# A change to a kernel

A Trainium2 kernel in raw Bass. Each change is traced through the code before it is run; then its result is given, and at the end why.

## The inputs

From the reference program:

~~~python
D_MODEL = 2048
BATCH = 1
SEQ = 256
DEPTH = 1
NUM_MIXERS = 2
N_GLA_LAYERS = (DEPTH + NUM_MIXERS - 1) // NUM_MIXERS
N_GDN_LAYERS = DEPTH // NUM_MIXERS
EPS = 1e-6
CHUNK = 64
PLE_DIM = 256
D_FF = ((8 * D_MODEL + 3 * 256 - 1) // (3 * 256)) * 256
GLA_HEADS = 4
GLA_DK = D_MODEL // (2 * GLA_HEADS)
GLA_DV = D_MODEL // GLA_HEADS
GLA_KEY_DIM = GLA_HEADS * GLA_DK
GLA_VAL_DIM = GLA_HEADS * GLA_DV
GLA_GATE_RANK = 16
GLA_GATE_NORM = 16.0
GLA_PROJ = 2 * GLA_KEY_DIM + 2 * GLA_VAL_DIM + 2 * GLA_GATE_RANK
GDN_QK_HEADS = D_MODEL // 128
GDN_V_HEADS = 2 * GDN_QK_HEADS
GDN_DK = 128
GDN_DV = 128
GDN_KEY_DIM = GDN_QK_HEADS * GDN_DK
GDN_VAL_DIM = GDN_V_HEADS * GDN_DV
GDN_CONV_DIM = 2 * GDN_KEY_DIM + GDN_VAL_DIM
CONV_W = 5
GDN_PROJ = GDN_CONV_DIM + GDN_VAL_DIM + 4 * GDN_V_HEADS
MLSTM_HEADS = 8
MLSTM_WIDTH = D_MODEL
MLSTM_HEAD_DIM = MLSTM_WIDTH // MLSTM_HEADS
QK_CONV_WIDTH = 4
POOL_GROUPS = 4
POOL_WIDTH = D_MODEL // 2
POOL_WINDOWS = (2, 4, 8, 16)
def setup_inputs(seed=0):
    out = dict(first_inputs(seed))
    for name, value in second_inputs(seed + 1).items():
        if name != "x":
            out[name + "_2"] = value
    return out
def setup_inputs(seed=0):
    import zlib
    import numpy as np
    out = dict(_drawn_inputs(seed))
    spreads = {}
    factors = {'ple_norm': 5.636, 'mlstm_i_bias_2': 64.0, 'qk_conv_b_2': 8.0, 'mlstm_norm_w_2': 3.043}
    for name, (base, spread) in spreads.items():
        noise = np.random.default_rng([zlib.crc32(name.encode()), seed]).standard_normal(out[name].shape)
        drawn = base * np.exp(spread * noise) if base else spread * noise
        out[name] = jnp.asarray(drawn.astype(out[name].dtype))
    for name, factor in factors.items():
        out[name] = (out[name] * factor).astype(out[name].dtype)
    return out
~~~

## The kernel

This version passes the check below. Parts that the changes do not touch are left out, as marked.

~~~python
from contextlib import ExitStack
import concourse.bass as bass
from concourse import mybir
F32 = mybir.dt.float32
F32R = mybir.dt.float32r
BF16 = mybir.dt.bfloat16
I8 = mybir.dt.int8
ACT = mybir.ActivationFunctionType
ALU = mybir.AluOpType
AX = mybir.AxisListType
P = 128
T = 256
D = 2048
EPS = 1e-6
DFF = 5632
HF = 256
NC = 512
RAW_SLOTS = 8
HL_SLOTS = 4
LAG = 3
# ... lines 21 to 26 stand in the diff
TOTALS = T - 4
KF, QB, QF, KB = range(4)
MH, MD = 8, 256
VW = 258
POOL_WINDOWS = (2, 4, 8, 16)
GAIN_ROWS = 16
VEC = {"mixer_norm": (0, GAIN_ROWS)}
_at = GAIN_ROWS
for _name, _rows in (("gla_out_norm", 4), ("ffn_norm", 16), ("ple_norm", 16),
                     ("final_norm", 16), ("norm_pre", 16), ("pool_scale", 8), ("mlstm_norm", 16)):
    VEC[_name] = (_at, _rows)
    _at += _rows
VEC_ROWS = _at
class Job:
    def __init__(self, name, n, granules, width=NC, per_granule=1):
# ... lines 42 to 45 left out
def plan():
    full = granules(16)
    jobs = [
        Job("lr", 1, granules(16, 16), 2 * RANK), Job("qk", 4, full), Job("v", 4, full), Job("og", 4, full),
        Job("wo", 4, full),
        Job("f1", 12, full, NC, 2), Job("f1o", 4, granules(24)),
        Job("f2", 10, full, NC, 2), Job("f2o", 4, granules(20)),
# ... lines 53 to 55 left out
        Job("oz", 8, full, NC, 2), Job("gb", 4, full), Job("ga", 4, full),
# ... lines 57 to 68 left out
    for name, n, split in (
            ("x", 4, 1), ("lr0", 1, 0), ("lr", 1, 0), ("qk", 4, 0), ("vec", 1, 0), ("o", 4, 0), ("y", 4, 1),
# ... lines 71 to 78 left out
def build(nc, x, p, mixer_norm, gla_w_in, gla_w_gate_up, gla_b_gate, gla_out_norm, gla_w_out,
# ... lines 80 to 83 left out
    JOBS, J = plan()
# ... lines 85 to 88 left out
    qkv_at = 5 * D + 2 * MH
    SRC = {
        "lr": (gin, lambda n: 2 * GK + 2 * D), "qk": (gin, lambda n: n * NC),
        "v": (gin, lambda n: 2 * GK + n * NC), "og": (gin, lambda n: 2 * GK + D + n * NC),
        "wo": (rows(gla_w_out), lambda n: n * NC),
        "f1": (fin, lambda n: n * HF), "f1o": (fout[:, 0:24, :], lambda n: n * NC),
        "f2": (fin, lambda n: (n + 12) * HF), "f2o": (fout[:, 24:44, :], lambda n: n * NC),
        "pp": (rows(ple_w_proj), lambda n: n * NC), "pg": (rows(ple_w_gate), lambda n: n * NC),
        "ub": (win, lambda n: qkv_at + n * NC), "zb": (win, lambda n: qkv_at + 1024 + n * NC),
        "pool": None,
        "if": (win, lambda n: 5 * D), "qk2": (win, lambda n: n * NC),
        "v2": (win, lambda n: 2 * D + n * NC), "oz": (win, lambda n: 3 * D + n * MD),
        "gb": (win, lambda n: qkv_at + 2048 + D + n * NC), "ga": (win, lambda n: qkv_at + 2048 + n * NC),
        "pb": (rows(w_pool), lambda n: n * NC), "pm": (rows(w_mlstm), lambda n: n * NC),
        "out": (rows(w_out2), lambda n: n * NC),
    }
    SECOND_HALF = {"f1": DFF, "f2": DFF, "oz": D}
    ctx = ExitStack()
    with ctx:
        base = (nc.sbuf_base + 63) // 64 * 64
        used_to = [base]
        def at(name, shape, dt, offset):
            return nc.alloc_sbuf_tensor_at(name, shape, dt, offset=offset)
        def own(name, shape, dt, size):
            offset = used_to[0]
# ... lines 114 to 120 stand in the diff
        xb_hi, xb_at = own("xb_hi", [P, 16, T], F32R, 16384)
        xb_lo, _ = own("xb_lo", [P, 16, T], F32R, 16384)
        H, h_at = own("H", [P, 2, D], F32, 16384)
        ident, _ = own("ident", [P, P], F32, 512)
        vec, _ = own("vec", [P, VEC_ROWS], F32, 4 * VEC_ROWS)
        cbias, _ = own("cbias", [P, 32], F32, 128)
        cw, _ = own("cw", [P, P], F32, 512)
        ssq, _ = own("ssq", [P, 6, 2, 4], F32, 192)
        msq, _ = own("msq", [P, 8, 2], F32, 64)
        rstd, _ = own("rstd", [P, 8, 2], F32, 64)
        S2 = 6
        half, _ = own("half", [P, 16], F32, 64)
        hss, _ = own("hss", [P, 16], F32, 64)
        hms, _ = own("hms", [P, 16], F32, 64)
        hrs, _ = own("hrs", [P, 16], F32, 64)
        junk, _ = own("junk", [P, NC], BF16, 1024)
        ov = used_to[0]
        room = nc.sbuf_usable_end - ov
        V = at("V", [P, 2, D], F32, xb_at)
        low = at("low", [P, 2 * GH, 2 * T], F32, xb_at)
        G = at("G", [P, GH, 2, 2, T], F32, xb_at + 16384)
        vec_raw = at("vec_raw", [P, 3, P], F32, h_at)
        gain_raw = at("gain_raw", [GAIN_ROWS, P], F32, xb_at + 16384)
        junk2 = at("junk2", [P, NC], F32, xb_at)
        o = ov
        stage = at("stage", [P, 2, NC], F32, o); o += 4096
        gates_at = o
        gates = at("gates", [P, 2, NC], F32, o); o += 4096
        phase = o
        qkT = at("qkT", [P, 16, T], F32, o); o += 16384
        A_T = at("A_T", [P, 2, 4, P], F32, o); o += 4096
# ... lines 152 to 172 stand in the diff
        small = o + 8192
        o += 16384
        U = at("U", [P, 2, 1024], F32, o)
        ZB = at("ZB", [P, 2, 1024], F32, o + 8192)
        VA = at("VA", [P, 2, MH, VW], F32, o)
        GA = at("GA", [P, 2, D], F32, o); o += 2 * MH * VW * 4
        yb_hi = at("yb_hi", [P, 8, T], F32R, o)
        npw_bc = at("npw_bc", [P, D], F32, o); o += 8192
        yb_lo = at("yb_lo", [P, 8, T], F32R, o); o += 8192
        W = at("W", [P, 384], F32, o); o += 1536
        PT = at("PT", [P, 384], F32, o); o += 1536
        aR = at("aR", [MH, T], F32, o); o += 1024
# ... lines 185 to 203 left out
        OUT = at("OUT", [P, 2, D], F32, xb_at)
        acc = [[ctx.enter_context(nc.psum_tensor(f"acc{a}{b}", [P, NC], F32)) for b in range(2)]
               for a in range(2)]
        tp = [ctx.enter_context(nc.psum_tensor(f"tp{b}", [P, NC], F32)) for b in range(2)]
        mx = [ctx.enter_context(nc.psum_tensor(f"mx{b}", [P, NC], F32)) for b in range(2)]
        def sem(name):
            return ctx.enter_context(nc.semaphore(name))
        landed = [sem(f"landed{i}") for i in range(RAW_SLOTS)]
        hi_ready, lo_ready, consumed = sem("hi_ready"), sem("lo_ready"), sem("consumed")
        evac = [sem("evac0"), sem("evac1")]
        tp_ready = sem("tp_ready")
        tp_read = [sem("tp_read0"), sem("tp_read1")]
        xt_hi = sem("xt_hi")
        ms_ready, rstd_ready, squared = sem("ms_ready"), sem("rstd_ready"), sem("squared")
        loads = {k: sem(f"load_{k}") for k in (
            "ident", "gain", "vec", "masks", "diag", "wgu", "xagain", "p", "fn", "windows", "gbias",
            "npw", "out")}
        x_landed = [sem(f"x_landed{i}") for i in range(4)]
        act_self, dve_self = sem("act_self"), sem("dve_self")
# ... lines 223 to 228 stand in the diff
        tree_ready, decay_ready, totals_ready = sem("tree_ready"), sem("decay_ready"), sem("totals_ready")
        xq_ready, xk_ready, x_ready = sem("xq_ready"), sem("xk_ready"), sem("x_ready")
        keys_ready = sem("keys_ready")
        p_ready, a_ready = sem("p_ready"), sem("a_ready")
        ho_ms, ho_rstd = sem("ho_ms"), sem("ho_rstd")
        f_gate = sem("f_gate")
        sgp_ready, h_ready = sem("sgp_ready"), sem("h_ready")
        hf_ready = [sem("hf_ready0"), sem("hf_ready1")]
        s2_ready = sem("s2_ready")
        abs_ready, ln_ready, logf_ready, scan_ready, em_ready = (
            sem("abs_ready"), sem("ln_ready"), sem("logf_ready"), sem("scan_ready"), sem("em_ready"))
        qk2_ready = sem("qk2_ready")
        oz_sg, oz_prod = sem("oz_sg"), sem("oz_prod")
        s_ready, w_ready, wexp_ready, wmask_ready, pt_ready = (
            sem("s_ready"), sem("w_ready"), sem("wexp_ready"), sem("wmask_ready"), sem("pt_ready"))
        ya_ready = [sem("ya_ready0"), sem("ya_ready1")]
        merged_ready = [sem("merged_ready0"), sem("merged_ready1")]
        x2_ready, y_ready = sem("x2_ready"), sem("y_ready")
# ... lines 247 to 251 left out
        def cols(n, size=NC):
            return slice(n * size, (n + 1) * size) if isinstance(n, int) else bass.ds(n * size, size)
# ... lines 254 to 270 left out
        DEST = {"x": (xa_hi, xa_lo), "y": (xb_hi, xb_lo), "wo": (xa_hi, xa_lo), "f2o": (xb_hi, xb_lo),
                "pg": (xa_hi, xa_lo), "ub": (xb_hi, xb_lo), "ya": (xb_hi, xb_lo), "pm": (xa_hi, xa_lo),
                "pool": (yb_hi, yb_lo), "pt": (pT_hi, pT_lo), "f1": (hid_hi, hid_lo), "f2": (hid_hi, hid_lo)}
        def xt_part(job, part, k):
            src = {"f1o": "f1", "f2o": "f2", "lr": "x", "qk": "x", "v": "x", "og": "x", "wo": "y", "f1": "wo", "f2": "wo",
# ... lines 276 to 293 left out
        def block_totals(h, i, odd):
            if i == 0:
                per_block = G[:, h, :, :, :].rearrange("p z c t -> p (z c) t")
            else:
                per_block = totals[:, 4 * h:4 * h + 4, total_at(i):total_at(i) + (T >> i)]
# ... lines 299 to 315 left out
        def after_head(name, n):
            if (name, n) == ("og", 1):
                return GH - 1
# ... lines 319 to 327 left out
        SQ = {"x": 0, "gla": 4, "wo": 4 + 2 * GH, "f2o": 12 + 2 * GH, "pg": 20 + 2 * GH,
              "mlstm": 36 + 2 * GH, "out": 36 + 2 * GH + 2 * MH}
        X_BANKS = [acc[0][0], acc[0][1], mx[0], mx[1], acc[1][0], acc[1][1], tp[0], tp[1]]
        @block.sync
        def _(sp):
            sp.dma_start(ident[:, :], c_ident).then_inc(loads["ident"], 16)
            for n in range(4):
                sp.dma_start(H[:, :, cols(n)], x[0, :, cols(n)].rearrange("(t p) d -> p t d", p=P)) \
                    .then_inc(x_landed[n], 16)
            def load(job, n, j, ns):
# ... lines 338 to 340 left out
                if not (isinstance(g, int) and g < RAW_SLOTS):
                    sp.wait_ge(lo_ready, g - RAW_SLOTS + 1)
                dst = raw[:, slot, 0:kc * job.w].rearrange("p (k n) -> p k n", k=kc)
                if job.name == "pool":
                    sp.dma_start(dst, pool_w[0, n, k0 * P:(k0 + 1) * P, :].rearrange("(k p) c -> p k c", p=P)) \
                        .then_inc(landed[slot], 16)
                    return
                src, first = SRC[job.name]
                if job.dmas == 2:
                    for a in range(2):
                        c = first(n) + a * SECOND_HALF[job.name]
                        sp.dma_start(dst[:, :, a * HF:(a + 1) * HF],
                                     src[:, k0:k0 + kc, bass.ds(c, HF)]).then_inc(landed[slot], 16)
                else:
                    sp.dma_start(dst, src[:, k0:k0 + kc, bass.ds(first(n), job.w)]) \
# ... lines 356 to 364 stand in the diff
                    sp.dma_start(diag2[:, :], c_diag).then_inc(loads["diag"], 16)
                if j == 7:
                    sp.wait_ge(squared, SQ["x"] + 4)
                    sp.wait_ge(squared_too, 4)
                    sp.wait_ge(x_turned, 8)
                    sp.dma_start(vec_raw[:, 0, :], conv_w[0].rearrange("w (f p) -> (w f) p", p=P)) \
                        .then_inc(loads["vec"], 16)
                    at_row = GAIN_ROWS
                    for ap in (gla_out_norm, ffn_norm, ple_norm, final_norm, norm_pre, pool_scale, mlstm_norm):
                        flat = ap if len(ap.shape) == 1 else ap[0]
                        n = flat.shape[0] // P
                        sp.dma_start(vec_raw[at_row:at_row + n, 1, :], flat.rearrange("(f p) -> f p", p=P)) \
                            .then_inc(loads["vec"], 16)
                        at_row += n
                    sp.dma_start(vec_raw[0:32, 2, :], conv_b[0].rearrange("(f p) -> f p", p=P)) \
                        .then_inc(loads["vec"], 16)
            for job in JOBS:
                if job.name in LOOPED:
                    for j in range(job.G):
                        load(job, 0, j, 0)
                    with sp.Fori(0, loop_passes(job)) as i:
# ... lines 386 to 390 left out
                else:
                    for n in range(job.n):
                        for j in range(job.G):
                            load(job, n, j, n)
                            if (job.name, n) == ("qk", 0):
                                constants_after(j)
            for n in range(4):
                for t in range(2):
                    sp.wait_ge(y_ready, 2 * n + t + 1)
                    sp.dma_start(out[0, t * P:(t + 1) * P, cols(n)], OUT[:, t, cols(n)]) \
                        .then_inc(loads["out"], 16)
            sp.wait_ge(loads["out"], 16 * 8)
# ... lines 403 to 409 stand in the diff
                nc.gpsimd.tensor_tensor(rstd[:, i, :], msq[:, i, :], half[:, 0:2], ALU.pow) \
                    .then_inc(rstd_ready, 1)
            def head_root(h):
                pool.wait_ge(ho_ms, h + 1)
                nc.gpsimd.tensor_tensor(hrs[:, 2 * h:2 * h + 2], hms[:, 2 * h:2 * h + 2], half[:, 0:2],
                                        ALU.pow).then_inc(ho_rstd, 1)
            inverse_root(0)
            for h in range(GH):
                head_root(h)
            inverse_root(1)
            inverse_root(2)
            for n in range(4):
# ... lines 422 to 428 left out
            pool.wait_ge(tp_ready, 2 * (J["pg"].r0 + 4))
# ... lines 430 to 443 left out
            pool.wait_ge(ho_ms, GH + 1)
# ... lines 445 to 447 left out
        def _(act):
            def split_hi(job, n, j, ns):
# ... lines 450 to 452 left out
                slot, hl = sg % RAW_SLOTS, sg % HL_SLOTS
                visit = n if job.name in LOOPED else (n * job.G + j) // RAW_SLOTS
                act.wait_ge(landed[slot], visit * (16 * job.dmas) + job.landed0[slot] + 16 * job.dmas)
                if not (isinstance(g, int) and g < HL_SLOTS):
                    act.wait_ge(consumed, g - HL_SLOTS + 1)
                nc.scalar.copy(w_hi[:, hl, 0:kc * job.w], raw[:, slot, 0:kc * job.w]).then_inc(hi_ready, 1)
            def xt_high(name, n, k_of, scale, full):
                r = J[name].r0 + n
                hi = DEST[name][0]
                for b in range(2):
                    act.wait_ge(tp_ready, 2 * r + b + 1)
                    k = k_of(b)
                    if scale is None:
                        ins = nc.scalar.copy(hi[:, bass.ds(k, full), :],
# ... lines 467 to 477 left out
            def evacuate(job, n, ns):
# ... lines 479 to 483 left out
                if name == "lr":
                    nc.scalar.copy(stage[0:2 * RANK, 0, 0:P], a[0][0:2 * RANK, 0:P]).then_inc(evac[0], 1)
                elif name in ("qk", "v", "qk2", "v2", "ub", "pp"):
                    w = job.w
                    scale = None if name == "pp" else rstd[:, 0 if name in ("qk", "v") else S2, 0:1]
                    dst = {"qk": stage, "qk2": stage, "v": V, "v2": VA, "ub": U, "pp": PPJ}[name]
                    src = a[0][:, 0:w]
                    if name in ("qk", "qk2"):
                        act.wait_ge(tp_ready, stage_free(job, n))
# ... lines 493 to 503 left out
                    if scale is None:
                        nc.scalar.copy(dst, src).then_inc(evac[0], 1)
# ... lines 506 to 550 left out
            def evacuate_transposed(job, n):
                name = job.name
                if name == "qk":
                    act.wait_ge(tp_ready, 2 * (job.r0 + n) + 1)
                    nc.scalar.activation(qkT[:, 4 * n:4 * n + 2, :],
                                         tp[0][:, :].rearrange("p (k t) -> p k t", k=2), ACT.Copy,
                                         scale=GDK ** -0.5 if n < 2 else 1.0).then_inc(tp_read[0], 1)
                elif name == "og":
                    for b in range(2):
                        act.wait_ge(tp_read[b], J["vec"].r0 + 1)
# ... lines 561 to 569 left out
            def qk2_silu(n):
                for b in range(2):
                    act.wait_ge(tp_read[b], J["qk2"].r0 + n + 1)
# ... lines 573 to 580 left out
            def decays(h):
                act.wait_ge(tree_ready, h // 2 + 1)
                own = G[:, h, :, :, :].rearrange("p z c t -> p (z c t)")
                nc.scalar.activation(own, own, ACT.Exp, scale=1.0 / GATE_NORM).then_inc(decay_ready, 1)
            def total_decays(h):
                act.wait_ge(tree_ready, 2 + len(LEVELS) - 2)
                own = totals[:, 4 * h:4 * h + 4, :].rearrange("p q b -> p (q b)")
                nc.scalar.activation(own, own, ACT.Exp, scale=1.0 / GATE_NORM).then_inc(totals_ready, 1)
            def gla_keys(h):
                if h:
                    act.wait_ge(p_ready, score(h, -1))
                else:
                    for b in range(2):
                        act.wait_ge(tp_read[b], J["qk"].r0 + 4)
                for a in (KF, KB):
                    ins = nc.scalar.copy(X[:, a, :, :], qkT[:, 8 + 2 * h:10 + 2 * h, :])
                ins.then_inc(xk_ready, 1)
            def gla_merge(h, i):
                act.wait_ge(x_ready, h * len(LEVELS) + i)
                for a, odd in ((KF, 0), (KB, 1)):
                    blocks = [ap.rearrange("p c (b two l) -> p c b two l", two=2, l=LEVELS[i])[:, :, :, odd, :]
                              for ap in (keys[:, :, :], X[:, a, :, :])]
                    ins = nc.scalar.copy(blocks[0], blocks[1])
                ins.then_inc(keys_ready, 1)
            def gla_squares(h):
                for t in range(2):
                    act.wait_ge(tp_ready, 2 * (J["o"].r0 + h) + t + 1)
                    squares(SQ["gla"] + 2 * h + t, hss[:, 2 * h + t:2 * h + t + 1], tp[t][:, :])
            def mlstm_squares(h):
                for t in range(2):
                    act.wait_ge(tp_read[t], J["num"].r0 + h + 1)
                    squares(SQ["mlstm"] + 2 * h + t, hss[:, 2 * h + t:2 * h + t + 1], VA[:, t, h, 0:MD])
            def after_split(job, n, j, ns):
# ... lines 614 to 616 left out
                if name == "qk" and n == 0 and j < 4:
                    squares(SQ["x"] + j, ssq[:, 0, 0, j:j + 1], H[:, 0, cols(j)])
                if name == "qk" and n == 2:
                    gk_exp_of(j)
                if name == "qk" and n == 3:
# ... lines 622 to 626 left out
                if name == "v" and n == 1 and j < GH - 1:
# ... lines 628 to 653 left out
                if pj is not None and pj.name == "pg" and j == 6:
                    for t in range(2):
                        act.wait_ge(hf_ready[t], pn + 1)
                        squares(SQ["pg"] + 4 * pn + 2 + t, ssq[:, 4, t, pn:pn + 1], H[:, t, cols(pn)])
                if name == "f2o" and n == 1 and j == JV(job, "") - 1:
                    xt_high("pt", 0, lambda b: b, None, 1)
                if pj is not None and j == JV(job, pj.name):
                    evacuate_transposed(pj, pn)
                if name == "qk" and n == 0 and j == 5:
                    act.wait_ge(rstd_ready, 1)
                    act.wait_ge(tp_ready, 2 * J["lr0"].r0 + 1)
                    nc.scalar.activation(stage[:, 0, P:P + 2 * RANK], tp[0][:, 0:2 * RANK], ACT.Copy,
                                         scale=rstd[:, 0, 0:1]).then_inc(tp_read[0], 1)
# ... lines 667 to 675 stand in the diff
                    act.wait_ge(act_self, 1)
                    nc.scalar.activation(lnf[:, :, :], lnf[:, :, :], ACT.Ln, bias=1.0).then_inc(ln_ready, 1)
                if name == "qk2" and n == 1 and j == 3:
                    act.wait_ge(scan_ready, 1)
                    nc.scalar.activation(emR[:, :], mR[:, :], ACT.Exp, scale=-1.0).then_inc(em_ready, 1)
                if name == "og" and n == 1 and j == LAG + 2:
                    act.wait_ge(p_ready, GH * (SCORES + 1))
                    act.wait_ge(xq_ready, GH)
                    act.wait_ge(xk_ready, GH)
                    act.dma_start(xagain[:, :, :], x[0].rearrange("(t p) d -> p t d", p=P)) \
                        .then_inc(loads["xagain"], 16)
                if name == "f2o" and n == 0 and j == job.G - 1:
                    for t in range(2):
                        act.wait_ge(evac[t], E(J["f2"], 9))
                    act.dma_start(p_tok[:, :, :], p[0, 0].rearrange("(t p) d -> p t d", p=P)) \
                        .then_inc(loads["p"], 16)
                if name == "pp" and n == 1:
                    act.wait_ge(consumed, done(J["f2o"], 3))
                    act.dma_start(fn_bc[:, :], final_norm.rearrange("(a d) -> a d", a=1)
                                  .broadcast_to([P, D])).then_inc(loads["fn"], 16)
                if name == "ub" and n == 0 and j == 7:
                    act.wait_ge(sgp_ready, 4)
                    act.dma_start(windows[:, :, :], c_windows.rearrange("p (g t) -> p g t", g=4)) \
                        .then_inc(loads["windows"], 16)
                    act.dma_start(gate_bias[:, 0:MH], i_bias.broadcast_to([P, MH])) \
                        .then_inc(loads["gbias"], 16)
                    act.dma_start(gate_bias[:, MH:2 * MH], f_bias.broadcast_to([P, MH])) \
                        .then_inc(loads["gbias"], 16)
                if name == "pm" and n == 0 and j == 0:
                    act.wait_ge(consumed, done(J["pb"], 3))
                    act.dma_start(npw_bc[:, :], norm_post.broadcast_to([P, D])).then_inc(loads["npw"], 16)
            act.dma_start(gain_raw[:, :], mixer_norm[0].rearrange("(f p) -> f p", p=P)).then_inc(loads["gain"], 16)
            act.wait_ge(gain_ready, 1)
            for i in range(8):
# ... lines 710 to 714 left out
                if i == 4:
                    split_hi(J["lr"], 0, 0, 0)
            for job in JOBS:
                def column_tile(n, ns):
                    for j in range(job.G):
                        if job.name != "lr":
# ... lines 721 to 733 left out
        def _(pe):
            def product(job, n, j, ns):
                g = gran(job, n, j)
                k0, kc = job.gr[j]
                hl = (job.g0 + ns * job.G + j) % HL_SLOTS
# ... lines 739 to 743 left out
                if ns == 0:
                    for r, b in needs(job, j):
                        pe.wait_ge(tp_read[b], r + 1)
                pe.wait_ge(lo_ready, g + 1)
                for kk in range(kc):
                    k = k0 + kk
                    if job.name == "lr" and k % 2 == 0:
                        pe.wait_ge(x_split, k // 2 + 1)
                    kx = 2 * n + k if job.name == "pool" else k
                    hi = w_hi[:, hl, kk * w:(kk + 1) * w]
# ... lines 754 to 756 left out
                    if job.name in ("lr", "if"):
# ... lines 758 to 772 left out
            def bank(r, b):
                if not isinstance(r, int) or r > 0:
                    pe.wait_ge(tp_read[b], r)
            def transpose_round(r, src_of, per_bank=2):
                for b in range(2):
# ... lines 778 to 782 left out
                    ins.then_inc(tp_ready, 1)
            def transposes(job, n):
                name = job.name
                if name not in ("lr", "qk", "og", "qk2", "pm", "wo", "f2o", "pg", "f1", "f2", "pool", "ub", "if"):
# ... lines 787 to 795 left out
                if name in ("lr", "if"):
                    r, w = J[name + "0"].r0, job.w
                    for t in range(2):
                        bank(r, t)
                        nc.tensor.transpose(tp[t][:, 0:w], stage[0:w, t, 0:P], ident[0:w, 0:w]) \
                            .then_inc(tp_ready, 1)
                elif name in ("qk", "qk2", "pm"):
                    transpose_round(r, lambda f, t: stage[:, t, f * P:(f + 1) * P])
                elif name in ("og", "wo", "f2o", "pg"):
                    transpose_round(r, lambda f, t: H[:, t, n * NC + f * P:n * NC + (f + 1) * P])
                elif name in ("f1", "f2", "pool"):
                    transpose_round(r, lambda f, t: stage[:, t, f * P:(f + 1) * P], 1)
                elif name == "ub":
                    pe.wait_ge(loads["windows"], 16)
                    for b in range(2):
# ... lines 811 to 818 left out
                        ins.then_inc(tp_ready, 1)
            def vectors():
                r = J["vec"].r0
                pe.wait_ge(loads["vec"], 16 * 9)
                bank(r, 0)
                nc.tensor.transpose(tp[0][:, 0:P], vec_raw[:, 0, :], ident[:, :])
                nc.tensor.transpose(tp[0][:, P:P + 32], vec_raw[0:32, 2, :], ident[0:32, 0:32]).then_inc(tp_ready, 1)
                bank(r, 1)
                nc.tensor.transpose(tp[1][:, 0:VEC_ROWS], vec_raw[0:VEC_ROWS, 1, :],
                                    ident[0:VEC_ROWS, 0:VEC_ROWS]).then_inc(tp_ready, 1)
            def lr_back():
                r = J["lr"].r0
                for z in range(2):
                    for t in range(2):
                        bank(r, t)
                    for t in range(2):
                        ins = nc.tensor.transpose(tp[z][0:RANK, t * P:(t + 1) * P],
                                                  stage[:, t, P + z * RANK:P + (z + 1) * RANK], ident[:, :])
                    ins.then_inc(tp_ready, 1)
            def gk_piece(i):
                h, z = i // 2, i % 2
# ... lines 840 to 851 stand in the diff
                if m < 2:
                    pe.wait_ge(gk_read, 2 * GH)
                else:
                    pe.wait_ge(a_ready, m - 1)
                return mx[m % 2]
            def gla_diagonal(h):
                if h == 0:
                    for b in range(2):
                        pe.wait_ge(tp_read[b], J["qk"].r0 + 4)
                to = score_bank(score(h, -1))
                for t in range(2):
                    s = slice(t * P, (t + 1) * P)
# ... lines 864 to 887 left out
            def gla_output(h):
# ... lines 889 to 891 left out
                for it in range(2):
# ... lines 893 to 896 left out
                    ins.then_inc(tp_ready, 1)
# ... lines 898 to 911 left out
            def mlstm_output(h):
# ... lines 913 to 919 left out
                nc.tensor.matmul(tp[0][:, 0:MD + 1], PT[:, 0:P], VA[:, 0, h, 0:MD + 1],
                                 start=True, stop=True).then_inc(tp_ready, 1)
                bank(r, 1)
                nc.tensor.matmul(tp[1][:, 0:MD + 1], PT[:, P:T], VA[:, 0, h, 0:MD + 1], start=True, stop=False)
                nc.tensor.matmul(tp[1][:, 0:MD + 1], PT[:, T:T + P], VA[:, 1, h, 0:MD + 1],
                                 start=False, stop=True).then_inc(tp_ready, 1)
            def mlstm_gates():
                r = J["if"].r0
                pe.wait_ge(logf_ready, 1)
                for b, src in ((0, gi[:, :, 0:MH]), (1, logf[:, :, :])):
# ... lines 930 to 932 left out
                    ins.then_inc(tp_ready, 1)
            def mlstm_columns():
                r = J["if"].r0 + 1
                pe.wait_ge(em_ready, 1)
                for b, src in ((0, bR), (1, emR)):
# ... lines 938 to 941 left out
                    ins.then_inc(tp_ready, 1)
            def after_granule(job, n, j, ns):
                name = job.name
                pj, pn = (job.prev, job.prev.n - 1 if job.prev else 0) if ns == 0 else (job, n - 1)
                if name == "qk" and n == 1:
# ... lines 947 to 964 left out
                if name == "f2o" and n == 1 and j == 2:
                    pe.wait_ge(loads["p"], 16)
                    transpose_round(J["pt"].r0, lambda f, t: p_tok[:, t, f * P:(f + 1) * P], 1)
                if name == "qk" and n == 0 and j == 6:
# ... lines 969 to 975 left out
            pe.wait_ge(loads["ident"], 16)
            pe.wait_ge(loads["gain"], 16)
# ... lines 978 to 1004 left out
        def _(dve):
# ... lines 1006 to 1010 left out
            def split_lo(job, n, j, ns):
# ... lines 1012 to 1014 left out
                slot, hl = sg % RAW_SLOTS, sg % HL_SLOTS
                dve.wait_ge(hi_ready, g + 1)
                nc.vector.tensor_tensor(w_lo[:, hl, 0:kc * job.w], raw[:, slot, 0:kc * job.w],
                                        w_hi[:, hl, 0:kc * job.w].bitcast(F32), ALU.subtract) \
                    .then_inc(lo_ready, 1)
            def xt_low(name, n, k_of, scale, full):
                hi, lo = DEST[name]
                for b in range(2):
                    dve.wait_ge(xt_hi, J[name].x0 + 2 * n + b + 1)
                    k = k_of(b)
                    if scale is None:
                        ins = nc.vector.tensor_tensor(
                            lo[:, bass.ds(k, full), :],
                            tp[b][:, 0:full * T].rearrange("p (k t) -> p k t", k=full),
                            hi[:, bass.ds(k, full), :].bitcast(F32), ALU.subtract)
                    else:
                        for f in range(full):
                            ins = nc.vector.scalar_tensor_tensor(
                                out=lo[:, k + f, :], in0=tp[b][:, f * T:(f + 1) * T], scalar=scale(k + f),
                                in1=hi[:, k + f, :].bitcast(F32), op0=ALU.mult, op1=ALU.subtract)
                    ins.then_inc(tp_read[b], 1)
            def mean_square(i, count):
                dve.wait_ge(squared, count)
                settle(nc.vector.tensor_reduce(msq[:, i, :], ssq[:, i, :, :], AX.X, ALU.add))
                nc.vector.tensor_scalar(msq[:, i, :], msq[:, i, :], 1.0 / D, EPS, ALU.mult, ALU.add) \
                    .then_inc(ms_ready, 1)
            def evacuate(job, n, ns):
# ... lines 1042 to 1046 left out
                if name == "lr":
                    dve.wait_ge(evac[0], E(job, 0))
                    nc.vector.tensor_copy(stage[0:2 * RANK, 1, 0:P], a[0][0:2 * RANK, P:T]).then_inc(evac[1], 1)
                elif name in ("qk", "v", "qk2", "v2", "ub", "pp"):
                    w = job.w
                    scale = None if name == "pp" else rstd[:, 0 if name in ("qk", "v") else S2, 1:2]
                    dst = {"qk": stage, "qk2": stage, "v": V, "v2": VA, "ub": U, "pp": PPJ}[name]
                    src = a[1][:, 0:w]
                    if name in ("qk", "qk2"):
                        dve.wait_ge(tp_ready, stage_free(job, n))
# ... lines 1057 to 1070 left out
                elif name in ("wo", "f1o", "f2o"):
                    if name == "wo":
                        dve.wait_ge(loads["xagain"], 16)
# ... lines 1074 to 1077 left out
                elif name in ("f1", "f2"):
                    dve.wait_ge(tp_ready, 2 * (job.r0 + n))
# ... lines 1080 to 1084 left out
                elif name == "pool":
                    for t in range(2):
                        dve.wait_ge(evac[t], E(J["zb"], 1))
                    dve.wait_ge(tp_ready, 2 * (job.r0 + n))
# ... lines 1089 to 1091 left out
                elif name == "if":
                    dve.wait_ge(tp_ready, 2 * J["if0"].r0)
# ... lines 1094 to 1096 left out
                elif name == "og":
                    for t in range(2):
                        dve.wait_ge(og_silu, 2 * n + t + 1)
                        dve.wait_ge(tp_read[t], J["o"].r0 + n + 1)
# ... lines 1101 to 1117 left out
                elif name == "pm":
# ... lines 1119 to 1121 left out
                    dve.wait_ge(tp_ready, 2 * (job.r0 + n))
# ... lines 1123 to 1126 left out
                elif name == "out":
                    dve.wait_ge(loads["npw"], 16)
# ... lines 1129 to 1132 left out
            def evacuate_transposed(job, n):
                name = job.name
                if name == "qk":
                    dve.wait_ge(tp_ready, 2 * (job.r0 + n) + 2)
                    nc.vector.tensor_scalar(qkT[:, 4 * n + 2:4 * n + 4, :],
                                            tp[1][:, :].rearrange("p (k t) -> p k t", k=2),
                                            GDK ** -0.5 if n < 2 else 1.0, None, ALU.mult) \
                        .then_inc(tp_read[1], 1)
                elif name == "og":
                    xt_low("y", n, lambda b: 4 * n + 2 * b, lambda k: vcol("gla_out_norm", k % 4), 2)
                elif name in ("wo", "f2o", "pg"):
                    xt_low(name, n, lambda b: 4 * n + 2 * b, lambda k: vcol(NORM_OF[name], k), 2)
                elif name in ("ub", "pm"):
                    xt_low(name, n, lambda b: 4 * n + 2 * b, None, 2)
                elif name in ("f1", "f2"):
                    xt_low(name, n, lambda b: 2 * n + b, None, 1)
# ... lines 1149 to 1157 stand in the diff
                if n:
                    dve.wait_ge(qk2_ready, 2 * n)
                for tap in range(3, -1, -1):
                    s = 3 - tap
                    for f in range(2):
                        k = 4 * n + 2 * b + f
                        w = cw[:, tap * 32 + k:tap * 32 + k + 1]
                        src = tp[b][:, f * T:(f + 1) * T - s]
                        dst = conv[:, 2 * b + f, s:T]
                        if tap == 3:
                            ins = nc.vector.tensor_scalar(dst, src, w, cbias[:, k:k + 1], ALU.mult, ALU.add)
                        else:
# ... lines 1170 to 1173 left out
                ins.then_inc(tp_read[b], 1)
            def gk_read_of(i):
# ... lines 1176 to 1178 left out
                nc.vector.scalar_tensor_tensor(out=piece(i), in0=low[:, i, :], scalar=2.0, in1=mx[i % 2][:, :],
                                               op0=ALU.mult, op1=ALU.subtract).then_inc(gk_read, 1)
            def vectors():
                dve.wait_ge(tp_ready, 2 * J["vec"].r0 + 2)
                nc.vector.tensor_copy(vec[:, GAIN_ROWS:VEC_ROWS], tp[1][:, GAIN_ROWS:VEC_ROWS]).then_inc(tp_read[1], 1)
                nc.vector.tensor_copy(cbias[:, :], tp[0][:, P:P + 32])
                nc.vector.tensor_copy(cw[:, :], tp[0][:, 0:P]).then_inc(tp_read[0], 1)
            def gk_decay(i):
                dve.wait_ge(gk_ln, i + 1)
                nc.vector.tensor_tensor(piece(i), low[:, i, :], piece(i), ALU.subtract).then_inc(g_ready, 1)
            def pair_sums(s):
                if s < 2:
                    dve.wait_ge(g_ready, 4 * s + 4)
                    dve.wait_ge(gk_ready, 2 * GH)
                    lines = slice(8 * s, 8 * s + 8)
                    below = G[:, 2 * s:2 * s + 2, :, :, :].rearrange("p h z c t -> p (h z c) t")
                    i = 1
                else:
                    dve.wait_ge(tree_ready, s)
                    lines = slice(0, 4 * GH)
                    below = totals[:, :, total_at(s - 1):total_at(s - 1) + (T >> (s - 1))]
                    i = s
                pairs = below.rearrange("p q (b two) -> p q b two", two=2)
                nc.vector.tensor_tensor(totals[:, lines, total_at(i):total_at(i) + (T >> i)],
                                        pairs[:, :, :, 0], pairs[:, :, :, 1], ALU.add).then_inc(tree_ready, 1)
            def gla_queries(h):
# ... lines 1205 to 1207 left out
                else:
                    for b in range(2):
                        dve.wait_ge(tp_read[b], J["qk"].r0 + 4)
# ... lines 1211 to 1214 left out
            def gla_grow(h, i):
# ... lines 1216 to 1222 left out
                for first, odd in ((QF, 1), (KF, 0)):
                    own = block_halves(first, odd, LEVELS[i])
                    ins = nc.vector.tensor_tensor(own, own, block_totals(h, i, 1 - odd), ALU.mult)
                ins.then_inc(x_ready, 1)
            def gla_diagonal(h):
                m = score(h, -1)
                dve.wait_ge(p_ready, m + 1)
                if h == 0:
                    dve.wait_ge(loads["diag"], 16)
                elif h >= 2:
                    dve.wait_ge(tp_ready, 2 * (J["o"].r0 + h - 1))
# ... lines 1234 to 1237 left out
            def gla_place(h, i):
# ... lines 1239 to 1244 left out
                else:
                    if h == 0 and i == 0:
                        dve.wait_ge(loads["masks"], 16)
# ... lines 1248 to 1260 left out
            def gla_normed(h):
                dve.wait_ge(ho_rstd, h + 1)
                for t in range(2):
                    nc.vector.tensor_scalar(H[:, t, cols(h)], tp[t][:, :], hrs[:, 2 * h + t:2 * h + t + 1], None,
                                            ALU.mult).then_inc(tp_read[t], 1)
# ... lines 1266 to 1272 left out
            def mlstm_probs(h):
                dve.wait_ge(wmask_ready, 2 * (h + 1))
                if h:
                    dve.wait_ge(tp_ready, 2 * (J["num"].r0 + h))
                nc.vector.scalar_tensor_tensor(out=PT[:, :], in0=mx[0][:, 0:T + P], scalar=MD ** -0.5,
                                               in1=W[:, :], op0=ALU.mult, op1=ALU.mult).then_inc(pt_ready, 1)
            def mlstm_divide(h):
                r = J["num"].r0 + h
                dve.wait_ge(tp_ready, 2 * r + 2)
# ... lines 1282 to 1290 left out
                for t in range(2):
                    nc.vector.tensor_scalar(VA[:, t, h, 0:MD], tp[t][:, 0:MD], rden[:, t:t + 1], None,
                                            ALU.mult).then_inc(tp_read[t], 1)
            def mlstm_gated(n):
                dve.wait_ge(ho_rstd, GH + 1)
                dve.wait_ge(tp_ready, 2 * (J["ya"].r0 + n))
# ... lines 1297 to 1304 left out
            def mlstm_forget():
                dve.wait_ge(loads["gbias"], 32)
                for t in range(2):
                    dve.wait_ge(tp_ready, 2 * J["if0"].r0 + t + 1)
                    nc.vector.scalar_tensor_tensor(
                        out=gi[:, t, :], in0=tp[t][:, 0:2 * MH], scalar=rstd[:, S2, t:t + 1],
                        in1=gate_bias[:, :], op0=ALU.mult, op1=ALU.add).then_inc(tp_read[t], 1)
                for t in range(2):
                    dve.wait_ge(tp_read[t], J["if0"].r0 + 1)
# ... lines 1314 to 1316 left out
            def mlstm_log_forget():
                dve.wait_ge(ln_ready, 1)
                nc.vector.scalar_tensor_tensor(out=logf[:, :, :], in0=gi[:, :, MH:2 * MH], scalar=0.0,
                                               in1=lnf[:, :, :], op0=ALU.min, op1=ALU.subtract) \
                    .then_inc(logf_ready, 1)
            def mlstm_scans():
                r = J["if"].r0
                dve.wait_ge(tp_ready, 2 * r + 2)
                dve.wait_ge(ones_set, 2)
                settle(nc.vector.tensor_copy(iR[:, :], tp[0][0:MH, 0:T]))
                nc.vector.tensor_copy(fR[:, :], tp[1][0:MH, 0:T]).then_inc(tp_read[1], 1)
                dve.wait_ge(tp_read[1], r + 1)
                settle(nc.vector.tensor_tensor_scan(Fc[:, :], ones8[:, :], fR[:, :], 0.0, ALU.mult, ALU.add))
                settle(nc.vector.tensor_tensor_scan(mR[:, :], fR[:, :], iR[:, :], 0.0, ALU.add, ALU.max))
                nc.vector.tensor_tensor(bR[:, :], iR[:, :], Fc[:, :], ALU.subtract).then_inc(tp_read[0], 1)
                nc.vector.tensor_tensor(aR[:, :], Fc[:, :], mR[:, :], ALU.subtract).then_inc(scan_ready, 1)
            def mlstm_columns():
                r = J["if"].r0 + 1
                dve.wait_ge(tp_ready, 2 * r + 2)
                nc.vector.tensor_copy(bT[:, :, :], tp[0][:, 0:2 * MH].rearrange("p (t h) -> p t h", t=2)) \
                    .then_inc(tp_read[0], 1)
                nc.vector.tensor_copy(emT[:, :, :], tp[1][:, 0:2 * MH].rearrange("p (t h) -> p t h", t=2)) \
                    .then_inc(tp_read[1], 1)
            def second_norms():
# ... lines 1341 to 1345 left out
                nc.vector.tensor_scalar(msq[:, 4, :], msq[:, 4, :], 1.0 / D, EPS, ALU.mult, ALU.add) \
# ... lines 1347 to 1350 left out
            def after_split(job, n, j, ns):
# ... lines 1352 to 1354 left out
                if name == "qk" and n == 0 and j < 4:
# ... lines 1356 to 1360 left out
                if name == "qk" and n == 0 and j == 4:
                    dve.wait_ge(squared_too, 4)
                    mean_square(0, SQ["x"] + 4)
                if name == "qk" and n == 1 and j >= LAG:
# ... lines 1365 to 1367 left out
                if name == "qk" and n == 2 and j < LAG:
                    gk_read_of(j - LAG + 8)
                if name == "qk" and n == 3 and j:
                    gk_decay(j - 1)
                if name == "v" and n == 0:
                    for s in ((), (0,), (1,), (2,), (3, 4), (5, 6), (), ())[j]:
                        pair_sums(s)
                    if j == 0:
                        gk_decay(2 * GH - 1)
# ... lines 1377 to 1403 left out
                if pj is not None and pj.name == "pg" and j == 5:
                    dve.wait_ge(loads["fn"], 16)
                    for t in range(2):
                        dve.wait_ge(squared, SQ["pg"] + 4 * pn + t + 1)
                        nc.vector.tensor_tensor(H[:, t, cols(pn)], H[:, t, cols(pn)], fn_bc[:, cols(pn)],
# ... lines 1409 to 1415 left out
                if name == "qk" and n == 0 and j == 5:
                    dve.wait_ge(rstd_ready, 1)
                    dve.wait_ge(tp_ready, 2 * J["lr0"].r0 + 2)
                    nc.vector.tensor_scalar(stage[:, 1, P:P + 2 * RANK], tp[1][:, 0:2 * RANK], rstd[:, 0, 1:2],
                                            None, ALU.mult).then_inc(tp_read[1], 1)
                if name == "qk" and n == 0 and j == 7:
# ... lines 1422 to 1447 left out
            for i in range(8):
                dve.wait_ge(xt_hi, i + 1)
                for f in range(2):
                    ins = nc.vector.scalar_tensor_tensor(
                        out=xa_lo[:, 2 * i + f, :], in0=X_BANKS[i][:, f * T:(f + 1) * T],
                        scalar=vcol("mixer_norm", 2 * i + f), in1=xa_hi[:, 2 * i + f, :].bitcast(F32),
                        op0=ALU.mult, op1=ALU.subtract)
                ins.then_inc(x_split, 1)
                if i == 4:
                    split_lo(J["lr"], 0, 0, 0)
            for job in JOBS:
                def column_tile(n, ns):
                    for j in range(job.G):
                        if job.name != "lr":
# ... lines 1462 to 1501 left out
_INS = ["x", "p", "mixer_norm", "gla_w_in", "gla_w_gate_up", "gla_b_gate", "gla_out_norm", "gla_w_out",
# ... lines 1503 to 1508 left out
def kernel(**inputs):
# ... lines 1510 to 1523 left out
    args.append(nc.dram_tensor("out_y", (1, T, D), F32, kind="ExternalOutput").ap())
# ... lines 1525 to 1527 left out
~~~

## The check

Each version is built for the chip and then run in the instruction-level simulator with its race detector on. The run must end, and the outputs must be finite and agree with the reference within bounds. A version can fail by a data race, a semaphore race, a deadlock, NaN or inf, wrong values, a read of memory that it has not written, or a refusal by the build. The simulator fills memory that was never written with NaN and refuses most reads of bytes that still belong to an earlier tile.

## Change 1, to the kernel above

~~~diff
--- before.py
+++ after.py
@@ -21,6 +21,8 @@
 GH, GDK, GDV = 4, 256, 512
 GK = GH * GDK
 RANK = 16
+LO_ROWS, HI_ROWS = 32, 64
+GATE_ROWS = HI_ROWS + RANK + 1
 GATE_NORM = 16.0
 LEVELS = [1, 2, 4, 8, 16, 32, 64]
 SCORES = len(LEVELS) + 1
@@ -114,7 +116,7 @@
             used_to[0] += (size + 31) // 32 * 32
             return at(name, shape, dt, offset), offset
         raw, _ = own("raw", [P, RAW_SLOTS, 2 * NC], F32, RAW_SLOTS * 4096)
-        w_hi, _ = own("w_hi", [P, HL_SLOTS, 2 * NC], F32R, HL_SLOTS * 4096)
+        w_hi, w_hi_at = own("w_hi", [P, HL_SLOTS, 2 * NC], F32R, HL_SLOTS * 4096)
         w_lo, _ = own("w_lo", [P, HL_SLOTS, 2 * NC], F32R, HL_SLOTS * 4096)
         xa_hi, xa_at = own("xa_hi", [P, 16, T], F32R, 16384)
         xa_lo, _ = own("xa_lo", [P, 16, T], F32R, 16384)
@@ -152,21 +154,23 @@
         X = at("X", [P, 4, 2, T], F32, o); o += 8192
         keys = at("keys", [P, 2, T], F32, o); o += 2048
         masks = at("masks", [P, 7, 2 * P], I8, o); o += 7 * 256
-        wgu = at("wgu", [RANK + 1, 2, GK], F32, o)
-        lrT = at("lrT", [RANK + 1, 2, T], F32, o + 8192)
-        totals = at("totals", [P, 4 * GH, TOTALS], F32, o); o += 4 * GH * TOTALS * 4
+        totals = at("totals", [P, 4 * GH, TOTALS], F32, o)
+        wgu = at("wgu", [GATE_ROWS, 2, GK], F32, o); o += 8192
+        wgu_split = at("wgu_split", [GATE_ROWS, 2, GK], F32R, o); o += 8192
+        lrT = at("lrT", [GATE_ROWS, 2, T], F32R, o); o += 2048
         diag2 = at("diag2", [P, 2 * P], F32, o); o += 1024
         assert o - ov <= room, (o - ov, room)
         xagain = at("xagain", [P, 2, D], F32, phase)
-        o = phase
+        hid_at = phase + (w_hi_at - phase) % NC
+        o = hid_at
         hid_hi = at("hid_hi", [P, 24, T], F32R, o); o += 24576
         hid_lo = at("hid_lo", [P, 24, T], F32R, o); o += 24576
         assert o - ov <= room, (o - ov, room)
-        pT_hi = at("pT_hi", [P, 2, T], F32R, phase + 20 * 1024)
-        pT_lo = at("pT_lo", [P, 2, T], F32R, phase + 24576 + 20 * 1024)
+        pT_hi = at("pT_hi", [P, 2, T], F32R, hid_at + 20 * 1024)
+        pT_lo = at("pT_lo", [P, 2, T], F32R, hid_at + 24576 + 20 * 1024)
         p_tok = at("p_tok", [P, 2, T], F32, gates_at)
         PPJ = at("PPJ", [P, 2, D], F32, phase)
-        fn_bc = at("fn_bc", [P, D], F32, phase + 24576)
+        fn_bc = at("fn_bc", [P, D], F32, hid_at + 24576)
         o = phase
         GB = at("GB", [P, 2, D], F32, o)
         windows = at("windows", [P, 4, 384], F32, o)
@@ -223,6 +227,7 @@
         half_set, ones_row_set, ones_set = sem("half_set"), sem("ones_row_set"), sem("ones_set")
         x_turned, x_split, gain_turned, gain_ready, squared_too = (
             sem("x_turned"), sem("x_split"), sem("gain_turned"), sem("gain_ready"), sem("squared_too"))
+        wgu_zero, wgu_hi, wgu_ready, lr_hi = sem("wgu_zero"), sem("wgu_hi"), sem("wgu_ready"), sem("lr_hi")
         gk_ready, gk_read, gk_min, gk_exp, gk_ln, g_ready = (
             sem("gk_ready"), sem("gk_read"), sem("gk_min"), sem("gk_exp"), sem("gk_ln"), sem("g_ready"))
         og_silu = sem("og_silu")
@@ -356,9 +361,11 @@
                         .then_inc(landed[slot], 16)
             def constants_after(j):
                 if j == 4:
-                    sp.dma_start(wgu[0:RANK, :, :], gla_w_gate_up[0].rearrange("z r d -> r z d")) \
-                        .then_inc(loads["wgu"], 16)
-                    sp.dma_start(wgu[RANK:RANK + 1, :, :], gla_b_gate).then_inc(loads["wgu"], 16)
+                    sp.wait_ge(wgu_zero, 1)
+                    for a in (0, LO_ROWS, HI_ROWS):
+                        sp.dma_start(wgu[a:a + RANK, :, :], gla_w_gate_up[0].rearrange("z r d -> r z d")) \
+                            .then_inc(loads["wgu"], 16)
+                        sp.dma_start(wgu[a + RANK:a + RANK + 1, :, :], gla_b_gate).then_inc(loads["wgu"], 16)
                 if j == 5:
                     sp.dma_start(masks[:, :, :], c_masks.rearrange("p (a i) -> p a i", a=7)) \
                         .then_inc(loads["masks"], 16)
@@ -403,7 +410,14 @@
         @block.gpsimd
         def _(pool):
             nc.gpsimd.memset(half[:, :], -0.5).then_inc(half_set, 1)
-            nc.gpsimd.memset(lrT[:, :, :], 1.0).then_inc(ones_row_set, 1)
+            nc.gpsimd.memset(wgu[:, :, :], 0.0).then_inc(wgu_zero, 1)
+            pool.wait_ge(wgu_zero, 1)
+            nc.gpsimd.memset(lrT[0:LO_ROWS, :, :].bitcast(F32), 1.0).then_inc(ones_row_set, 1)
+            pool.wait_ge(ones_row_set, 1)
+            nc.gpsimd.memset(lrT[LO_ROWS:HI_ROWS, :, :].bitcast(F32), 0.0).then_inc(ones_row_set, 1)
+            pool.wait_ge(ones_row_set, 2)
+            nc.gpsimd.memset(lrT[HI_ROWS:GATE_ROWS, :, :].bitcast(F32), 1.0).then_inc(ones_row_set, 1)
+            pool.wait_ge(ones_row_set, 3)
             pool.wait_ge(half_set, 1)
             def inverse_root(i):
                 pool.wait_ge(ms_ready, i + 1)
@@ -667,9 +681,14 @@
                 if name == "gb" and j == 7:
                     xt_high("ya", n, lambda b: 4 * n + 2 * b, lambda k: vcol("mlstm_norm", k), 2)
                 if name == "qk" and n == 0 and j == 7:
-                    act.wait_ge(tp_ready, 2 * J["lr"].r0 + 1)
-                    act.wait_ge(ones_row_set, 1)
-                    nc.scalar.copy(lrT[0:RANK, 0, :], tp[0][0:RANK, 0:T]).then_inc(tp_read[0], 1)
+                    act.wait_ge(ones_row_set, 3)
+                    for z in range(2):
+                        act.wait_ge(tp_ready, 2 * J["lr"].r0 + z + 1)
+                        for a in (0, HI_ROWS):
+                            nc.scalar.copy(lrT[a:a + RANK, z, :], tp[z][0:RANK, 0:T]).then_inc(lr_hi, 1)
+                if name == "qk" and n == 0 and j == 6:
+                    act.wait_ge(loads["wgu"], 96)
+                    nc.scalar.copy(wgu_split[:, :, :], wgu[:, :, :]).then_inc(wgu_hi, 1)
                 if name == "qk2" and n == 0 and j == 6:
                     act.wait_ge(abs_ready, 1)
                     nc.scalar.activation(lnf[:, :, :], minus_abs_f[:, :, :], ACT.Exp).then_inc(act_self, 1)
@@ -840,12 +859,12 @@
                 if i == 0:
                     for b in range(2):
                         pe.wait_ge(tp_read[b], J["lr"].r0 + 1)
-                    pe.wait_ge(loads["wgu"], 32)
+                    pe.wait_ge(wgu_ready, 1)
                 if i >= 2:
                     pe.wait_ge(gk_read, i - 1)
                 for c in range(2):
                     ins = nc.tensor.matmul(mx[i % 2][:, c * T:(c + 1) * T],
-                                           wgu[:, z, (2 * h + c) * P:(2 * h + c + 1) * P], lrT[:, z, :],
+                                           wgu_split[:, z, (2 * h + c) * P:(2 * h + c + 1) * P], lrT[:, z, :],
                                            start=True, stop=True)
                 ins.then_inc(gk_ready, 1)
             def score_bank(m):
@@ -1149,9 +1168,15 @@
                 elif name == "pool":
                     xt_low(name, n, lambda b: 2 * n + b, lambda k: vcol("pool_scale", k), 1)
             def lr_transposed():
-                dve.wait_ge(tp_ready, 2 * J["lr"].r0 + 2)
-                dve.wait_ge(ones_row_set, 1)
-                nc.vector.tensor_copy(lrT[0:RANK, 1, :], tp[1][0:RANK, 0:T]).then_inc(tp_read[1], 1)
+                dve.wait_ge(wgu_hi, 1)
+                own = slice(HI_ROWS, GATE_ROWS)
+                nc.vector.tensor_tensor(wgu_split[own, :, :], wgu[own, :, :], wgu_split[own, :, :].bitcast(F32),
+                                        ALU.subtract).then_inc(wgu_ready, 1)
+                dve.wait_ge(ones_row_set, 3)
+                for z in range(2):
+                    dve.wait_ge(lr_hi, 2 * z + 2)
+                    nc.vector.tensor_tensor(lrT[LO_ROWS:LO_ROWS + RANK, z, :], tp[z][0:RANK, 0:T],
+                                            lrT[0:RANK, z, :].bitcast(F32), ALU.subtract).then_inc(tp_read[z], 1)
             def convolve(n, b):
                 job = J["qk2"]
                 dve.wait_ge(tp_ready, 2 * (job.r0 + n) + b + 1)
~~~

### Trace

1. The hunks, in order.
- Constants: `LO_ROWS, HI_ROWS = 32, 64`, `GATE_ROWS` = 81.
- `own("w_hi")` also returns `w_hi_at`.
- Layout: `wgu` grows to 81 partitions and still lies over `totals`. New `wgu_split` (F32R) lies at o+8192. `lrT` becomes F32R at o+16384, and `diag2` follows it. `hid_hi`, `hid_lo`, `pT_hi`, `pT_lo` and `fn_bc` move to `hid_at`.
- New semaphores: `wgu_zero`, `wgu_hi`, `wgu_ready`, `lr_hi`.
- SP: waits `wgu_zero`, then six DMAs into `wgu`.
- GpSimd: one memset of `wgu`, three of `lrT`.
- ScalarE: a `wgu_split` copy at j == 6, and four `lrT` copies from `tp[0]`, `tp[1]` at j == 7.
- TensorE: `gk_piece` waits `wgu_ready` and reads `wgu_split`.
- VectorE: `lr_transposed` has three subtractions and now gives both `tp_read` increments.

2. Space and aliases. `totals` takes 16 × 252 × 4 = 16128 bytes. The old advance was 16128 + 1024 = 17152. The new one is 8192 + 8192 + 2048 + 1024 = 19456, which is 2304 more.
This phase sums to 4096 + 4096 + 16384 + 4096 + 8192 + 2048 + 1792 + 19456 = 60160. The FFN phase was 8192 + 49152 = 57344 and gains at most 511. The third phase shows 8192 + 16384 + 16512 + 16384 + 1536 + 1536 + 1024 = 61568 before its omitted lines, so 60160 lies under a size that already fits.
`totals` covers `wgu` and most of `wgu_split`. Its first writer, `pair_sums(0)`, waits `dve.wait_ge(gk_ready, 2 * GH)`, so all eight `gk_piece` reads are complete by then.

3. The shift. `hid_at - phase` is below 512 and a multiple of 32, since both offsets advance in multiples of 32. Does a shifted buffer meet a new neighbour? `PPJ` spans phase to phase+16384. `pT_hi` starts at hid_at+20480, `fn_bc` spans hid_at+24576 to +32768, and `pT_lo` starts at +45056. These keep their places inside `hid_hi` and `hid_lo`, and none enters `PPJ`. The offsets of `small` and its tenants are partly left out.

4. Arithmetic. The contraction runs over 81 rows.
- Rows 0–15: w_hi × lr_hi. Row 16: b_hi × 1.
- Rows 32–47: w_hi × lr_lo. Row 48: b_hi × 0.
- Rows 64–79: w_lo × lr_hi. Row 80: b_lo × 1.
- Rows 17–31 are 0 × 1 and rows 49–63 are 0 × 0.
The sum is the split product plus one bias. Every row of `wgu` is zeroed first, `wgu_split[:, :, :]` copies all 81, and the three memsets cover `lrT` rows 0–80. No unwritten byte reaches the matmul.

5. The `wgu` chain. The memset increments `wgu_zero`, and `sp.wait_ge(wgu_zero, 1)` precedes the DMAs. Six DMAs at 16 each give 96, and `act.wait_ge(loads["wgu"], 96)` is the full count. The ScalarE copy therefore follows the memset through the DMAs. `dve.wait_ge(wgu_hi, 1)` orders the in-place subtraction on rows 64–80, and `pe.wait_ge(wgu_ready, 1)` carries both writes to TensorE.
Can the j == 6 wait close a cycle? SP issues the constants after the load of granule 4 of "qk" column 0. That load waits at most on `lo_ready` of a granule eight earlier, well before ScalarE's j == 6. The chain is open.

6. `ones_row_set`. Each increment is followed by a `pool.wait_ge` to 1, 2 and 3, so the increments are ordered. Both readers wait for 3. The memsets start at partitions 0, 32 and 64 and write disjoint rows.

7. PSUM round r = `J["lr"].r0`. `lr_back` writes `tp[0]`, raising `tp_ready` to 2r+1, then `tp[1]`, raising it to 2r+2. ScalarE for z = 0 waits 2r+1 and copies twice, so `lr_hi` reaches 2. For z = 1 it waits 2r+2 and `lr_hi` reaches 4.
VectorE reads `tp[0]` at `lr_hi` ≥ 2, while ScalarE may be reading `tp[1]`, which is another bank. It reads `tp[1]` at ≥ 4. The Trainium skill, "PSUM — Partial Sum Buffer", counts a read against a read on one bank and quadrant as a collision, and `dve.wait_ge(lr_hi, 2 * z + 2)` prevents it. With one in-order producer and one increment per copy, the value 2 means both z = 0 copies.
Each `tp_read[z]` still gains one, to r+1. It comes from the last reader, so `pe.wait_ge(tp_read[b], J["lr"].r0 + 1)` covers `lrT` rows 0–15, 32–47 and 64–79.

8. Removed waits. VectorE lost `tp_ready` ≥ 2r+2, which `lr_hi` now implies. ScalarE lost its `tp_read[0]` increment. At j == 5 ScalarE raised `tp_read[0]` for round "lr0", and `lr_back` waits on it through `bank(r, t)`. VectorE's increment follows that through `tp_ready` and `lr_hi`, so the counter stays ordered. ScalarE now also needs `tp_ready` 2r+2 at j == 7, which comes from the same `lr_back` call at TensorE's j == 6 as 2r+1. The call of `lr_transposed` at VectorE's j == 7 is left out.

9. Operand legality.
- `wgu_split[own] = wgu[own] - wgu_split[own]` has two SBUF inputs, both starting at partition 64. The Trainium skill, "VectorE: DVE Perf Modes", says the compiler refuses differing start partitions among SBUF inputs, and these agree.
- The `lrT[32:48]` subtraction has one PSUM input at partition 0 and one SBUF input at partition 0. The output starts at 32, a quadrant start, with 16 partitions.
- ScalarE writes partitions 64–79 from PSUM partitions 0–15. On a shift between input and output quadrants for this engine the Trainium skill does not say.
- The matmul has both operands F32R from partition 0, with 81 rows and 256 columns into half of bank `mx[i % 2]`. Each is `start=True, stop=True`, so the second clears bits only and leaves the first half's data intact.
- The DMAs copy F32 to F32 with no cast on SP.

10. Producers of F32R bytes. `lrT` rows 16, 48–63 and 80 are written by GpSimd through `.bitcast(F32)` and read by the matmul as F32R. Can the values differ? 1.0 and 0.0 are exact under any rounding, so the numbers hold. Whether the build accepts an F32-typed write feeding an F32R matmul operand, or an 81-row F32R contraction, the Trainium skill does not say. This stays an open risk of refusal, not a shown fault.

11. Weighing. Steps 4 to 8 show full coverage, matching counts and ordered PSUM access. The riskiest new access is VectorE reading `tp[z]` beside ScalarE's copies, closed by `dve.wait_ge(lr_hi, 2 * z + 2)`. Next comes the overlap of `totals` with `wgu_split`, closed by `dve.wait_ge(gk_ready, 2 * GH)`. The remaining doubt is a build refusal from steps 9 and 10, which no printed line establishes. The version is expected to pass.

Verdict before the run: it passes the check (chance of passing: 66 in 100).

### Result

The version passed the check. It also gave the right result on a Trainium2 chip.

## Why change 1 passed

A near version failed with a data race:

~~~text
RaceCondition: Serialization hazard (Pool instruction with Q7 core 0 writing SBUF partitions 64-79 then Pool instruction with Q7 core 4 writing SBUF partitions 64-79): the earlier instruction is Pool instruction #9 and engine Pool is only synchronized with Pool instructions through #8 when the current instruction issues; two Q7 cores both reading, or both writing, the same 16 SBUF partitions at the same time can corrupt data and hang the Pool engine (seen on trn2 hardware). Make the Pool engine wait for the earlier instruction's completion before it issues the current one.
Earlier instruction:
[cut]
~~~

From that version to this one:

~~~diff
--- before.py
+++ after.py
@@ -418,4 +418,5 @@
             pool.wait_ge(ones_row_set, 2)
             nc.gpsimd.memset(lrT[HI_ROWS:GATE_ROWS, :, :].bitcast(F32), 1.0).then_inc(ones_row_set, 1)
+            pool.wait_ge(ones_row_set, 3)
             pool.wait_ge(half_set, 1)
             def inverse_root(i):
~~~

The tightest place is the GpSimd queue after the new memsets. The last memset, `lrT[HI_ROWS:GATE_ROWS, :, :]`, covers partitions 64–80, and the message shows Q7 core 0 writing partitions 64–79 in the earlier instruction, likely this memset. The next Pool engine instruction is likely the `tensor_tensor` of `inverse_root(0)`, which writes `rstd[:, i, :]` over all 128 partitions, with core 4 writing 64–79. The message's rule decides the case: two Q7 cores writing the same 16 SBUF partitions at once can corrupt data and hang the engine. These two write different tensors, so the hazard goes by partition group. Without `pool.wait_ge(ones_row_set, 3)`, only `half_set` and `ms_ready` stand between them, and neither waits for the last memset. That line makes Pool wait for its completion.

The Trainium skill, "GPSIMD Engine Reference", says consecutive Pool instructions are no barrier between cores. Before the change, the single `lrT` memset started at partition 0 over 17 rows, so cores likely matched their own partitions. The version ran correctly on a chip; the near version on a chip is not run.

The trace in hindsight. The forecast was right, but the trace missed the sharpest risk. Step 6 came nearest: it quoted the `pool.wait_ge` to 1, 2 and 3, yet read them only as ordering increments, took "write disjoint rows" as comfort, and never paired the last memset with the next Pool write, `rstd[:, i, :]`. Step 11 therefore ranked `lr_hi` as the riskiest access. One detail is wrong: step 10 lists too few GpSimd-written rows, since `lrT` rows 17–31 also keep the 1.0 of the first memset, as step 4 has it; its conclusion stands. Steps 3, 5 and 8 rested partly on left-out lines (tenants of `small`, the granule number behind `lo_ready`, the calls of `lr_back` and `lr_transposed`). The build and chip results settle the doubts of steps 9 and 10: the ScalarE quadrant shift, the F32-bitcast memsets and the 81-row F32R matmul are accepted and correct here.

To carry over. When a raw Bass change adds a GpSimd instruction that starts at a partition other than 0, check that a Pool wait or an explicit drain shows it complete before any later Pool instruction in which a different Q7 core writes the same 16-partition group that it writes, or reads one that it reads, even in a different tensor.
